# A change to a kernel

A Trainium2 kernel in Tile. Each change is traced through the code before it is run; then its result is given, and at the end why.

## The inputs

From the reference program:

~~~python
D_MODEL = 1024
BATCH = 1
SEQ = 512
DEPTH = 1
D_PLE = 256
M_HEADS = 4
M_QK = 128
M_V = 256
M_WIDTH = M_HEADS * M_V
M_CHUNK = 64
CONV_W = 4
A_HEADS = 8
A_DH = 64
A_WIDTH = A_HEADS * A_DH
IDX_HEADS = 8
IDX_DH = 64
TOPK_MAX = 256
Q_BLOCK = 128
REL_BUCKETS = 32
REL_MAX_DIST = 128
D_MIX = M_WIDTH + A_WIDTH
EPS = 1e-6
PROJ_SIZES = [
    M_HEADS * M_QK,
    M_HEADS * M_QK,
    M_WIDTH,
    M_WIDTH,
    M_WIDTH,
    2 * M_HEADS,
    A_WIDTH,
    A_WIDTH,
    A_WIDTH,
    A_WIDTH,
    IDX_HEADS * IDX_DH,
    IDX_DH,
    IDX_HEADS,
]
PROJ_TOTAL = int(sum(PROJ_SIZES))
SPLIT_POINTS = [int(v) for v in np.cumsum(PROJ_SIZES)[:-1]]
kernel_name = "hybrid_mlstm_dsa_parallel_heads"
_drawn_inputs = setup_inputs
def setup_inputs(seed: int = 0) -> dict:
    key = jax.random.key(seed)
    ks = jax.random.split(key, 16)
    f32 = jnp.float32
    x = jax.random.normal(ks[0], (BATCH, SEQ, D_MODEL), f32)
    p = jax.random.normal(ks[1], (DEPTH, BATCH, SEQ, D_PLE), f32)
    w_in = jax.random.normal(ks[2], (DEPTH, D_MODEL, PROJ_TOTAL), f32) * D_MODEL ** -0.5
    i_bias = 0.1 * jax.random.normal(ks[3], (DEPTH, M_HEADS), f32)
    f_bias = jnp.linspace(3.0, 6.0, M_HEADS, dtype=f32)[None] + 0.1 * jax.random.normal(ks[4], (DEPTH, M_HEADS), f32)
    b_gate = jnp.concatenate([i_bias, f_bias], axis=-1)
    conv_w = jax.random.normal(ks[5], (DEPTH, CONV_W, 2 * M_HEADS * M_QK), f32) * CONV_W ** -0.5
    w_out = jax.random.normal(ks[6], (DEPTH, D_MIX, D_MODEL), f32) * D_MIX ** -0.5
    norm_in = 1.0 + 0.1 * jax.random.normal(ks[7], (DEPTH, D_MODEL), f32)
    m_norm = 1.0 + 0.1 * jax.random.normal(ks[8], (DEPTH, M_WIDTH), f32)
    rel_bias = 0.5 * jax.random.normal(ks[9], (REL_BUCKETS, A_HEADS), f32)
    w_ple = jax.random.normal(ks[10], (DEPTH, D_PLE, D_MODEL), f32) * D_PLE ** -0.5
    w_ple_gate = jax.random.normal(ks[11], (DEPTH, D_MODEL, D_MODEL), f32) * D_MODEL ** -0.5
    norm_final = 1.0 + 0.1 * jax.random.normal(ks[12], (D_MODEL,), f32)
    return {"x": x, "p": p, "w_in": w_in, "b_gate": b_gate, "conv_w": conv_w, "w_out": w_out,
            "norm_in": norm_in, "m_norm": m_norm, "rel_bias": rel_bias, "w_ple": w_ple,
            "w_ple_gate": w_ple_gate, "norm_final": norm_final}
def setup_inputs(seed=0):
    import zlib
    import numpy as np
    out = dict(_drawn_inputs(seed))
    spreads = {}
    factors = {}
    for name, (base, spread) in spreads.items():
        noise = np.random.default_rng([zlib.crc32(name.encode()), seed]).standard_normal(out[name].shape)
        drawn = base * np.exp(spread * noise) if base else spread * noise
        out[name] = __import__('jax').numpy.asarray(drawn.astype(out[name].dtype))
    for name, factor in factors.items():
        out[name] = (out[name] * factor).astype(out[name].dtype)
    return out
~~~

## The kernel

This version passes the check below.

~~~python
import heapq
import math
from contextlib import ExitStack
from itertools import chain
import numpy as np
import concourse.bass as bass
import concourse.tile as tile
from concourse import mybir
from concourse.masks import make_identity
from concourse._compat import with_exitstack
F32 = mybir.dt.float32
F32R = mybir.dt.float32r
AF = mybir.ActivationFunctionType
OP = mybir.AluOpType
PSUM = bass.MemoryType.PSUM
DRAM = bass.MemoryType.DRAM
P = 128
S = 512
D = 1024
NT = S // P
KT = D // P
MH, MQK, MV = 4, 128, 256
AH, DH = 8, 64
IH, IDH = 8, 64
TOPK = min(256, S // 4)
BUCKETS, MAXDIST = 32, 128
DPLE = 256
EPS = 1e-6
NTMP, NHM, NKEEP = 7, 3, 37
COST_SC, COST_CV, COST_TK, COST_MX, RATE_M, RATE_A = 1.2, 1.6, 2.0, 2.0, 3.5, 3.9
SPLITP = range(40, 62, 2)
NR, NW, NS = 3, 4, 1
QK0 = 10
POOLW = (0, 1, 2)
SW = 1664
BIG = 1e30
C_MQ, C_MK, C_MV, C_MO, C_MZ = 0, 512, 1024, 2048, 3072
C_IF = 4096
C_AQ, C_AK, C_AV, C_AZ = 4104, 4616, 5128, 5640
C_IQ, C_IK, C_IW = 6152, 6664, 6728
@with_exitstack
def block_kernel(ctx: ExitStack, tc: tile.TileContext, x, p, w_in, b_gate, conv_w, w_out, norm_in,
                 m_norm, rel_bias, w_ple, w_ple_gate, norm_final, buckets, out):
    nc = tc.nc
    V, A, G, T = nc.vector, nc.scalar, nc.gpsimd, nc.tensor
    def pool(name, bufs=1, space=None):
        kw = {} if space is None else {"space": space}
        return ctx.enter_context(tc.tile_pool(name=name, bufs=bufs, **kw))
    cp = pool("const")
    wp = pool("weights")
    sp = pool("slots")
    dp = pool("scratch", space=DRAM)
    pp = pool("psum", space=PSUM)
    def urgent():
        return tc.high_priority(offset=4000)
    def slot(tag, bufs, dtype=F32, shape=(P, S), name=None):
        return sp.tile(list(shape), dtype, tag=tag, bufs=bufs, name=name or tag)
    def tmp(name, dtype=F32, shape=(P, S)):
        return slot("t", NTMP, dtype, shape, name)
    def keep(name, dtype=F32, shape=(P, S)):
        return slot("L", NKEEP, dtype, shape, name)
    def mm_bank(name):
        return pp.tile([P, S], F32, tag="mm", bufs=4, name=name)
    def x_bank(name, shape=(P, S)):
        return pp.tile(list(shape), F32, tag="x", bufs=4, name=name)
    def col(name, n=1, bufs=1):
        return cp.tile([P, n], F32, tag=name, bufs=bufs, name=name)
    def f(ap):
        return ap.bitcast(F32)
    xs = [[keep(f"x{i}_{c}") for c in range(2)] for i in range(NT)]
    with urgent():
        for i in range(NT):
            for c in range(2):
                nc.sync.dma_start(xs[i][c], x[0, i * P:(i + 1) * P, c * S:(c + 1) * S])
    vrows = cp.tile([48, P], F32, name="vrows")
    with urgent():
        nc.gpsimd.dma_start(vrows[0:8, :], norm_in[0].rearrange("(k p) -> k p", p=P))
        nc.gpsimd.dma_start(vrows[8:16, :], m_norm[0].rearrange("(k p) -> k p", p=P))
        nc.gpsimd.dma_start(vrows[16:48, :], conv_w[0].rearrange("j (k p) -> (j k) p", p=P))
    ident = cp.tile([P, P], F32, name="ident")
    make_identity(nc, ident)
    neghalf = col("neghalf", 16)
    G.memset(neghalf, -0.5)
    vcols = cp.tile([P, 56], F32, name="vcols")
    def g_in(kt):
        return vcols[:, kt:kt + 1]
    def g_m4(c):
        return vcols[:, 48 + c:49 + c]
    def cw(j, c):
        return vcols[:, 16 + 8 * j + c:17 + 8 * j + c]
    uH = sp.tile([P, KT, S], F32R, tag="uH", bufs=1, name="uH")
    uL = sp.tile([P, KT, S], F32R, tag="uL", bufs=1, name="uL")
    ss = cp.tile([P, NT, 4], F32, name="ss")
    KP = 2
    plan, loaded, ready, count = [], {}, {}, [0, 0, 0]
    def slab(src, k0, nk, cols):
        plan.append(([src[k0 * P:(k0 + nk) * P, c:c + m] for c, m in cols], nk))
    def load(k):
        srcs, nk = plan[k]
        n = sum(src.shape[1] for src in srcs)
        raw = wp.tile([P, KP * S], F32, tag="raw", bufs=NR, name="raw")[:, 0:nk * n].rearrange("p (k n) -> p k n", n=n)
        o = 0
        for src in srcs:
            m = src.shape[1]
            nc.sync.dma_start(raw[:, :, o:o + m], src.rearrange("(k p) c -> p k c", p=P))
            o += m
        loaded[k] = raw
    def split(k):
        raw = loaded.pop(k)
        nk, n = raw.shape[1:]
        h = wp.tile([P, KP * S], F32R, tag="wh", bufs=NW, name="wh")[:, 0:nk * n].rearrange("p (k n) -> p k n", n=n)
        l = wp.tile([P, KP * S], F32R, tag="wl", bufs=NW, name="wl")[:, 0:nk * n].rearrange("p (k n) -> p k n", n=n)
        ready[k] = h, l
        halves = [slice(0, nk // 2), slice(nk // 2, nk)]
        jobs.extend((k, A.activation, (h[:, q, :], raw[:, q, :], AF.Copy)) for q in halves)
        E = G if k in SPLITP else V
        jobs.extend((k, E.tensor_tensor, (l[:, q, :], raw[:, q, :], f(h)[:, q, :], OP.subtract)) for q in halves)
    jobs = []
    def work():
        k, fn, args = jobs.pop(0)
        fn(*args)
        if (not jobs or jobs[0][0] != k) and count[0] < len(plan):
            load(count[0])
            count[0] += 1
    def feed(k):
        while count[1] < min(k + NS + 1, len(plan)):
            split(count[1])
            count[1] += 1
        while jobs and jobs[0][0] <= k:
            work()
    def piece():
        k = count[2]
        feed(k)
        count[2] += 1
        return ready.pop(k)
    back, credit, clock, due, pace = [], [0.0], [0], [], [1.0]
    def later(n, fn, *args):
        heapq.heappush(due, (clock[0] + n, len(order), fn, args))
        order.append(None)
    order = []
    def tick():
        clock[0] += 1
        if jobs:
            work()
        while due and due[0][0] <= clock[0]:
            _, _, fn, args = heapq.heappop(due)
            fn(*args)
        credit[0] += pace[0]
        while back and credit[0] >= 0.0:
            g = back[0]
            cost = next(g, None)
            if cost is None:
                back.remove(g)
            else:
                credit[0] -= cost
        if not back:
            credit[0] = 0.0
    def pair(b):
        return [(C_AK + P * b, P), (C_AQ + P * b, P)]
    for cols in ([(C_IQ, S)], [(C_MQ, S)], [(C_MK, S)], [(C_MV, S)], [(C_MV + S, S)], [(C_MO, S)], [(C_MZ, S)],
                 [(C_MO + S, S)], [(C_MZ + S, S)], pair(0), [(C_AV, S)], pair(1), pair(2), pair(3), [(C_AZ, S)]):
        nk = KP * S // sum(m for _, m in cols)
        for k0 in range(0, KT, nk):
            slab(w_in[0], k0, nk, cols)
    for half in (range(0, 8, KP), range(8, 12, KP)):
        for c in range(2):
            for k0 in half:
                slab(w_out[0], k0, KP, [(c * S, S)])
    for c in range(2):
        slab(w_ple[0], 0, 2, [(c * S, S)])
        for k0 in range(0, KT, KP):
            slab(w_ple_gate[0], k0, KP, [(c * S, S)])
    def dense_fm(nb, evac, tok0=0, name="fm"):
        nt = S - tok0
        banks = [mm_bank(f"{name}{b}") for b in range(nb)]
        k0 = 0
        while k0 < KT:
            h, l = piece()
            nk = h.shape[1]
            for b in range(nb):
                bs = slice(b * P, (b + 1) * P)
                for k in range(nk):
                    kt = k0 + k
                    T.matmul(banks[b][:, 0:nt], h[:, k, bs], uH[:, kt, tok0:], start=(kt == 0), stop=False)
                    T.matmul(banks[b][:, 0:nt], h[:, k, bs], uL[:, kt, tok0:], start=False, stop=False)
                    T.matmul(banks[b][:, 0:nt], l[:, k, bs], uH[:, kt, tok0:], start=False, stop=(kt == KT - 1))
                    if kt == KT - 1:
                        evac(b, banks[b])
                    tick()
                    yield
            k0 += nk
    def dense_tm(aH, aL, kts, evac, name="tm", late=False):
        banks = [mm_bank(f"{name}{i}") for i in range(NT)]
        for k0 in range(0, len(kts), KP):
            sub = kts[k0:k0 + KP]
            h, l = piece()
            steps = [(i, k) for i in range(NT) for k in range(KP)]
            if late and k0 + KP >= len(kts):
                steps.sort(key=lambda t: t[1])
            for i, k in steps:
                kt = sub[k]
                first = k0 + k == 0
                last = k0 + k == len(kts) - 1
                T.matmul(banks[i], aH(kt, i), h[:, k, :], start=first, stop=False)
                T.matmul(banks[i], aH(kt, i), l[:, k, :], start=False, stop=False)
                T.matmul(banks[i], aL(kt, i), h[:, k, :], start=False, stop=last)
                if last:
                    evac(i, banks[i])
                tick()
                yield
    def run(*gens):
        for g in gens:
            for _ in g:
                pass
    def weave(main, fill, rate):
        due = 0.0
        for k, _ in enumerate(main):
            due += rate(k)
            while due >= 1.0:
                due -= 1.0
                next(fill, None)
        run(fill)
    def u_h(kt, i):
        return uH[:, kt, i * P:(i + 1) * P]
    def u_l(kt, i):
        return uL[:, kt, i * P:(i + 1) * P]
    gb = cp.tile([P, 2], F32, name="gb")
    G.memset(gb[:, 0:1], 0.0)
    G.memset(gb[:, 1:2], 1.0)
    G.memset(gb[64:72, 1:2], float(IH) ** -0.5)
    NM = 108
    wv = w_in[0].rearrange("(k p) c -> p k c", p=P)
    qi, iqp, iqw, xt = {}, {}, {}, {}
    def evac_iq(b, ps):
        n = S - P
        half = [slice(0, 64), slice(64, 128)]
        for s in range(2):
            t = qi[2 * b + s] = keep(f"qi{2 * b + s}", F32R, (P, n))
            A.activation(t[half[s], :], ps[half[s], 0:n], AF.Copy, scale=IDH ** -0.5)
        for s in range(2):
            t = qi[2 * b + s]
            V.scalar_tensor_tensor(t[half[1 - s], :], ps[half[s], 0:n], IDH ** -0.5, f(t[half[s], :]),
                                   op0=OP.mult, op1=OP.subtract)
    def iq_step(b, kt):
        h, l = iqw[kt // KP]
        k, bs, n = kt % KP, slice(b * P, (b + 1) * P), S - P
        if b not in iqp:
            iqp[b] = mm_bank(f"iq{b}")
        T.matmul(iqp[b][:, 0:n], h[:, k, bs], uH[:, kt, P:], start=(kt == 0), stop=False)
        T.matmul(iqp[b][:, 0:n], l[:, k, bs], uH[:, kt, P:], start=False, stop=False)
        T.matmul(iqp[b][:, 0:n], h[:, k, bs], uL[:, kt, P:], start=False, stop=(kt == KT - 1))
    def misc_step(kt):
        T.matmul(mps[0:NM, :], mh[:, kt, :], uH[:, kt, :], start=(kt == 0), stop=False)
        T.matmul(mps[0:NM, :], ml[:, kt, :], uH[:, kt, :], start=False, stop=False)
        T.matmul(mps[0:NM, :], mh[:, kt, :], uL[:, kt, :], start=False, stop=(kt == KT - 1))
    def turn(kt, i):
        T.transpose(xt[kt][:, i * P:(i + 1) * P], xs[i][kt // 4][:, (kt % 4) * P:(kt % 4 + 1) * P], ident)
    def spread(i):
        T.transpose(rps[:, i * P:(i + 1) * P], ss[:, i, 3:4].to_broadcast([P, P]), ident)
    def weights(kt):
        q, k = kt // KP, kt % KP
        if k == 0:
            iqw[q] = [wp.tile([P, KP, S], F32R, tag=t, bufs=NW, name=t) for t in ("wh", "wl")]
        h, l = iqw[q]
        A.activation(h[:, k, :], loaded[q][:, k, :], AF.Copy)
        (G if kt in POOLW else V).tensor_tensor(l[:, k, :], loaded[q][:, k, :], f(h)[:, k, :], OP.subtract)
    us = {}
    def scaled(kt):
        us[kt] = tmp("u")
        V.scalar_tensor_tensor(us[kt], xt[kt], g_in(kt), rB, op0=OP.mult, op1=OP.mult)
    def high(kt):
        A.activation(uH[:, kt, :], us[kt], AF.Copy)
    def low(kt):
        V.tensor_tensor(uL[:, kt, :], us.pop(kt), f(uH[:, kt, :]), OP.subtract)
    load(0)
    load(1)
    EN = mybir.EngineType
    with tc.manual_schedule(engines={EN.PE, EN.DVE, EN.Activation, EN.Pool}):
        for kt in range(4):
            xt[kt] = mm_bank(f"xt{kt}")
        vps = x_bank("vps")
        xt[4], xt[5] = x_bank("xt4"), x_bank("xt5")
        rps = x_bank("rps")
        for i in range(NT):
            if i == 3:
                T.transpose(vps[:, 0:48], vrows, ident[0:48, 0:48])
                V.tensor_copy(vcols[:, 0:48], vps[:, 0:48])
                V.tensor_scalar(vcols[:, 48:56], vcols[:, 8:16], 0.25, None, op0=OP.mult)
            for kt in range(4):
                turn(kt, i)
            for c in range(2):
                junk = tmp("junk")
                A.activation(junk, xs[i][c], AF.Square, scale=D ** -0.5, accum_out=ss[:, i, c:c + 1])
            V.scalar_tensor_tensor(ss[:, i, 2:3], ss[:, i, 0:1], EPS, ss[:, i, 1:2], op0=OP.add, op1=OP.add)
            G.tensor_tensor(ss[:, i, 3:4], ss[:, i, 2:3], neghalf[:, 0:1], OP.pow)
        for i in range(3):
            spread(i)
        weights(0)
        turn(4, 0)
        turn(4, 1)
        turn(4, 2)
        spread(3)
        turn(4, 3)
        for i in range(NT):
            turn(5, i)
        rB = tmp("rB")
        A.activation(rB, rps, AF.Copy)
        xt[6] = x_bank("xt6")
        for i in range(NT):
            turn(6, i)
        for kt in range(KT):
            if kt == 0:
                scaled(0)
                scaled(1)
            high(kt)
            low(kt)
            if kt < KT - 1:
                weights(kt + 1)
            if kt < KT - 2:
                scaled(kt + 2)
            if kt == 0:
                mraw = wp.tile([P, KT, 80], F32, tag="raw", bufs=NR, name="mraw")
                nc.sync.dma_start(mraw[:, :, 0:72], wv[:, :, C_IK:C_IK + 72])
                nc.sync.dma_start(mraw[:, :, 72:80], wv[:, :, C_IF:C_IF + 8])
                nc.sync.dma_start(gb[72:76, 0:1], b_gate[0, 0:4].rearrange("(h o) -> h o", o=1))
                nc.sync.dma_start(gb[104:108, 0:1], b_gate[0, 4:8].rearrange("(h o) -> h o", o=1))
                load(2)
                load(3)
            if kt == 3:
                mh = wp.tile([P, KT, NM], F32R, tag="wh", bufs=NW, name="mh")
                ml = wp.tile([P, KT, NM], F32R, tag="wl", bufs=NW, name="ml")
                G.memset(f(mh)[:, :, 76:104], 0.0)
                G.memset(f(ml)[:, :, 76:104], 0.0)
                for a, b, n in ((0, 0, 76), (104, 76, 4)):
                    A.activation(mh[:, :, a:a + n], mraw[:, :, b:b + n], AF.Copy)
                    G.tensor_tensor(ml[:, :, a:a + n], mraw[:, :, b:b + n], f(mh)[:, :, a:a + n], OP.subtract)
            if kt == 7:
                feed(5)
            for b in range(min(kt + 1, 4)):
                for k in range(kt if b < kt or kt >= 4 else 0, kt + 1):
                    iq_step(b, k)
            if kt == 2:
                xt[7] = x_bank("xt7")
                for i in range(NT):
                    turn(7, i)
            if kt == 5:
                mps = x_bank("mps")
                for k in range(6):
                    misc_step(k)
            if kt == 6:
                for q in range(4):
                    loaded.pop(q)
                for q in range(4, 4 + NR):
                    load(q)
                count[:] = [4 + NR, 4, 4]
        misc_step(6)
        misc_step(7)
    ctx.enter_context(tc.manual_schedule(engines={EN.PE, EN.DVE, EN.Activation, EN.Pool}))
    for b in range(4):
        evac_iq(b, iqp[b])
    k1 = keep("ik1", F32R)
    k2 = keep("ik2", F32R)
    rw = [keep(f"rows{r}") for r in range(4)]
    for o in (0, 64):
        A.activation(k1[o:o + 64, :], mps[0:64, :], AF.Copy)
    A.activation(rw[0][64:76, :], mps[64:76, :], AF.Identity, bias=gb[64:76, 0:1], scale=gb[64:76, 1:2])
    A.activation(rw[0][96:108, :], mps[96:108, :], AF.Identity, bias=gb[96:108, 0:1])
    for o in (0, 64):
        V.tensor_tensor(k2[o:o + 64, :], mps[0:64, :], f(k1[0:64, :]), OP.subtract)
    iwt = cp.tile([P, NT, 12], F32, name="iwt")
    rb = cp.tile([BUCKETS, AH], F32, name="rb")
    nc.sync.dma_start(rb, rel_bias)
    oh = tmp("oh", shape=(BUCKETS, S))
    nc.sync.dma_start(oh, buckets)
    tv = sp.tile([P, SW], F32, tag="sH", bufs=1, name="tv")[0:AH, 0:S]
    V.memset(tv[:, 256:S], BIG)
    tdram = dp.tile([AH, P, S], F32, name="tdram")
    def prepare():
        yield 10.0
        iw_ps = x_bank("iw_ps")
        for i in range(1, NT):
            T.transpose(iw_ps[:, i * 12:(i + 1) * 12], rw[0][64:76, i * P:(i + 1) * P], ident[64:76, 64:76])
        yield 1.0
        V.tensor_copy(iwt[:, 1:, :], iw_ps[:, 12:48].rearrange("p (i c) -> p i c", c=12))
        tv_ps = x_bank("tv_ps")
        T.matmul(tv_ps[0:AH, :], rb, oh, start=True, stop=True)
        yield 2.0
        V.tensor_copy(tv[:, 0:256], tv_ps[0:AH, 0:256])
        yield 2.0
        nc.scalar.dma_start(tdram[:, :, 0:384],
                            tv[:, 0:384].rearrange("h (o c) -> h o c", o=1).to_broadcast([AH, P, 384]))
    def load_bias():
        t = sp.tile([P, AH, 2 * P], F32, tag="tz", bufs=1, name="tz")
        nc.scalar.dma_start(t, bass.AP(tensor=tdram.tensor, offset=tdram.offset + P - 1,
                                     ap=[[S - 1, P], [P * S, AH], [1, 2 * P]]))
        return t
    mqk = {}
    def conv(c, raw):
        y = mqk[c]
        for j in range(1, 4):
            V.scalar_tensor_tensor(y[:, j:], raw[:, 0:S - j], cw(3 - j, c), y[:, j:], op0=OP.mult, op1=OP.add)
            yield COST_CV
        A.activation(raw, y, AF.Tanh, scale=0.5)
        yield COST_CV
        V.scalar_tensor_tensor(y, raw, 1.0, y, op0=OP.add, op1=OP.mult)
        yield 1.0
    def evac_qk(c0):
        def go(b, ps):
            c = c0 + b
            y = mqk[c] = keep(f"mqk{c}")
            raw = keep(f"raw{c}")
            A.activation(raw, ps, AF.Copy)
            A.activation(y, ps, AF.Copy, scale=cw(3, c))
            back.insert(len(back) - 1, conv(c, raw))
        return go
    fr = [r[96:108, :] for r in rw]
    lr = [r[64:76, :] for r in rw]
    ones = col("ones")
    G.memset(ones, 1.0)
    OFF = [0, 512, 896, 1152]
    adram = dp.tile([MH, 1280], F32, name="adram")
    def sequences():
        A.activation(fr[1], fr[0], AF.Abs)
        A.activation(fr[2], fr[1], AF.Exp, scale=-1.0)
        yield 3.0
        A.activation(fr[1], fr[2], AF.Ln, bias=1.0)
        yield 3.0
        V.scalar_tensor_tensor(lr[2], fr[0], 0.0, fr[1], op0=OP.min, op1=OP.subtract)
        yield 1.0
        V.tensor_tensor_scan(lr[1], lr[2], lr[0], 0.0, op0=OP.add, op1=OP.max)
        yield 2.0
        arow = sp.tile([P, SW], F32, tag="sL", bufs=1, name="arow")
        ar = arow[64:76]
        for j in range(NT):
            n = S - j * P
            seg = ar[:, OFF[j]:OFF[j] + n]
            V.tensor_tensor_scan(seg, ones[64:76, :].to_broadcast([12, n]), lr[2][:, j * P:], 0.0, op0=OP.mult, op1=OP.add)
            yield 1.0
            V.tensor_tensor(lr[3][:, j * P:(j + 1) * P], lr[0][:, j * P:(j + 1) * P], seg[:, 0:P], OP.subtract)
            V.tensor_tensor(seg, seg, lr[1][:, j * P:], OP.subtract)
            yield 1.0
        later(2, nc.scalar.dma_start, adram, arow[72:76, 0:1280])
    sel, ended = {}, [False]
    def scores():
        def summed(sc, r, i, h):
            w = iwt[:, i, h:h + 1]
            if h == 0:
                V.tensor_scalar(sc, r, w, None, op0=OP.mult)
            else:
                V.scalar_tensor_tensor(sc, r, w, sc, op0=OP.mult, op1=OP.add)
        def causal(sc, i):
            G.affine_select(out=sc[:, i * P:], in_=sc[:, i * P:], compare_op=OP.is_ge, fill=-1e38, base=0,
                            pattern=[[-1, P]], channel_multiplier=1)
        for i in range(1, NT):
            n = (i + 1) * P
            sc = sel[i] = keep(f"sc{i}", shape=(P, n))
            for h in range(IH):
                ps = x_bank("is_ps", (P, n))
                lhs = qi[h][:, (i - 1) * P:i * P]
                T.matmul(ps, lhs, k1[:, 0:n], start=True, stop=False)
                T.matmul(ps, lhs, k2[:, 0:n], start=False, stop=True)
                r = tmp("relu", shape=(P, n))
                later(1, A.activation, r, ps, AF.Relu)
                later(2, summed, sc, r, i, h)
                yield COST_SC
            later(4, causal, sc, i)
    def topk():
        for r in range(TOPK // 8):
            for i in range(1, NT):
                m8 = col(f"m8_{i}", 8, bufs=2)
                V.max(out=m8, in_=sel[i])
                yield COST_TK / 2
                V.match_replace(out=sel[i], in_to_replace=m8, in_values=sel[i], imm_value=-3e38)
                yield COST_TK / 2
        for i in range(1, NT):
            V.tensor_scalar(sel[i], sel[i], -2e38, BIG, op0=OP.is_gt, op1=OP.mult)
            yield 1.0
        ended[0] = True
    back += [prepare(), scores(), sequences(), topk()]
    run(dense_fm(4, evac_qk(0), name="mq"), dense_fm(4, evac_qk(4), name="mk"))
    vH, vL = {}, {}
    def evac_mv(c):
        def go(i, ps):
            for d, dd in ((0, vH), (1, vL)):
                dd[i, c] = keep(f"v{d}_{i}_{c}", F32R, (P, 2, MV + 2))
            src = ps.rearrange("p (h v) -> p h v", h=2)
            G.memset(f(vH[i, c])[:, :, MV:], 1.0)
            G.memset(f(vL[i, c])[:, :, MV:], 0.0)
            A.activation(vH[i, c][:, :, 0:MV], src, AF.Copy)
            later(1, V.tensor_tensor, vL[i, c][:, :, 0:MV], src, f(vH[i, c])[:, :, 0:MV], OP.subtract)
        return go
    for c in range(2):
        run(dense_tm(u_h, u_l, list(range(KT)), evac_mv(c), name="mv"))
    gcol = cp.tile([P, 2, NT, MH], F32, name="gcol")
    def gate_columns():
        gc_ps = x_bank("gc_ps")
        for q, r in ((0, 3), (1, 1)):
            for i in range(NT):
                o = (q * NT + i) * 12
                T.transpose(gc_ps[:, o:o + 12], lr[r][:, i * P:(i + 1) * P], ident[64:76, 64:76])
            yield 1.0
        yield 1.0
        gc = gc_ps[:, 0:96].rearrange("p (q i c) -> p q i c", q=2, c=12)
        V.tensor_copy(gcol[:, 0], gc[:, 0, :, 8:12])
        V.tensor_scalar(gcol[:, 1], gc[:, 1, :, 8:12], -43.0, None, op0=OP.max)
        yield 2.0
        A.activation(gcol[:, 1], gcol[:, 1], AF.Exp, scale=-2.0)
        yield 2.0
        V.tensor_scalar(gcol[:, 1], gcol[:, 1], EPS, None, op0=OP.mult)
    back.insert(0, gate_columns())
    go = {}
    def evac_o(b0):
        def ev(b, ps):
            go[b0 + b] = keep(f"go{b0 + b}")
            A.activation(go[b0 + b], ps, AF.Tanh, scale=0.5)
        return ev
    def evac_z(b0):
        def ev(b, ps):
            sz = tmp("sz")
            g = go[b0 + b]
            A.activation(sz, ps, AF.Tanh, scale=0.5)
            later(1, V.scalar_tensor_tensor, sz, sz, 1.0, ps, OP.add, OP.mult)
            later(2, V.scalar_tensor_tensor, g, g, 1.0, sz, OP.add, OP.mult)
        return ev
    def gates_oz(c):
        yield from dense_fm(4, evac_o(4 * c), name="o")
        yield from dense_fm(4, evac_z(4 * c), name="z")
    mixH, mixL = {}, {}
    def split_mix(h):
        for c in (2 * h, 2 * h + 1):
            mixH[c], mixL[c] = keep(f"mixH{c}", F32R), keep(f"mixL{c}", F32R)
            A.activation(mixH[c], go[c], AF.Copy)
            yield COST_MX
            V.tensor_tensor(mixL[c], go[c], f(mixH[c]), OP.subtract)
            yield COST_MX
    qkH, qkL = {}, {}
    def split_qk(h):
        for c in (h, 4 + h):
            y = mqk.pop(c)
            qkH[c], qkL[c] = keep(f"qkH{c}", F32R), keep(f"qkL{c}", F32R)
            A.activation(qkH[c], y, AF.Copy)
            later(2, V.tensor_tensor, qkL[c], y, f(qkH[c]), OP.subtract)
    ex, sHL = {}, {}
    def decays_load(h, j):
        n = S - j * P
        e = ex[h, j] = tmp("e", shape=(P, n))
        nc.scalar.dma_start(e, bass.AP(tensor=adram.tensor, offset=adram.offset + h * 1280 + OFF[j],
                                       ap=[[0, P], [1, n]]))
    def decays(h, j):
        e = ex[h, j]
        G.affine_select(out=e[:, 0:P], in_=e[:, 0:P], compare_op=OP.is_ge, fill=-BIG, base=0,
                        pattern=[[1, P]], channel_multiplier=-1)
        later(2, A.activation, e, e, AF.Exp, gcol[:, 0, j, h:h + 1])
    def state_scores(h, j):
        if j == 0:
            sHL[h] = [sp.tile([P, SW], F32R, tag=t, bufs=1, name=t) for t in ("sH", "sL")]
        sH, sL = sHL[h]
        n = S - j * P
        seg = slice(OFF[j], OFF[j] + n)
        e = ex.pop((h, j))
        ps = x_bank("st_ps", (P, n))
        js, ts = slice(j * P, (j + 1) * P), slice(j * P, S)
        T.matmul(ps, qkH[4 + h][:, js], qkH[h][:, ts], start=True, stop=False)
        T.matmul(ps, qkH[4 + h][:, js], qkL[h][:, ts], start=False, stop=False)
        T.matmul(ps, qkL[4 + h][:, js], qkH[h][:, ts], start=False, stop=True)
        later(1, V.scalar_tensor_tensor, e, ps, 0.25 * MQK ** -0.5, e, OP.mult, OP.mult)
        later(2, A.activation, sH[:, seg], e, AF.Copy)
        later(3, V.tensor_tensor, sL[:, seg], e, f(sH[:, seg]), OP.subtract)
    def numerators(h, i):
        sH, sL = sHL[h]
        c = h // 2
        ps = x_bank("nm_ps", (P, MV + 2))
        for j in range(i + 1):
            o = OFF[j] + (i - j) * P
            aH, aL = sH[:, o:o + P], sL[:, o:o + P]
            bH, bL = vH[j, c][:, h % 2, :], vL[j, c][:, h % 2, :]
            T.matmul(ps, aH, bH, start=(j == 0), stop=False)
            T.matmul(ps, aH, bL, start=False, stop=False)
            T.matmul(ps, aL, bH, start=False, stop=(j == i))
        st = col("st", 4, bufs=4)
        hm = sp.tile([P, MV], F32, tag="hm", bufs=NHM, name="hm")
        def squares():
            A.activation(st[:, 0:1], ps[:, MV:MV + 1], AF.Square, scale=EPS ** 0.5)
            A.activation(hm, ps[:, 0:MV], AF.Square, scale=MV ** -0.5, accum_out=st[:, 1:2])
        def factor():
            V.scalar_tensor_tensor(st[:, 2:3], st[:, 0:1], gcol[:, 1, i, h:h + 1], st[:, 1:2], op0=OP.max, op1=OP.add)
            G.tensor_tensor(st[:, 3:4], st[:, 2:3], neghalf[:, 0:1], OP.pow)
        def turned():
            hp = x_bank("hp_ps", (P, MV))
            for q in range(2):
                T.transpose(hp[:, q * P:(q + 1) * P], hm[:, q * P:(q + 1) * P], ident)
            later(1, gate, hp)
        def gate(hp):
            for q in range(2):
                g = go[2 * h + q][:, i * P:(i + 1) * P]
                V.scalar_tensor_tensor(g, hp[:, q * P:(q + 1) * P], g_m4(2 * h + q), g, op0=OP.mult, op1=OP.mult)
            if i == NT - 1:
                back.insert(0, split_mix(h))
        later(1, squares)
        later(2, factor)
        later(4, A.activation, hm, ps[:, 0:MV], AF.Copy, 0.0, st[:, 3:4])
        later(8, turned)
    def mlstm():
        steps = [(fn, h, k) for h in range(MH) for fn in (state_scores, numerators) for k in range(NT)]
        for k, (fn, h, i) in enumerate(steps):
            fn(h, i)
            for ahead, prep in ((1, decays), (2, decays_load)):
                if k + ahead < len(steps) and steps[k + ahead][0] is state_scores:
                    later(1, prep, *steps[k + ahead][1:])
            if fn is numerators and i == 0 and h < MH - 1:
                later(2, split_qk, h + 1)
            yield
    az = {}
    def evac_az(b, ps):
        az[b] = keep(f"az{b}")
        A.activation(az[b], ps, AF.Tanh, scale=0.5)
        later(1, V.scalar_tensor_tensor, az[b], az[b], 1.0, ps, OP.add, OP.mult)
    av = {}
    def evac_av(i, ps):
        t = av[i] = sp.tile([P, AH, 2 * DH], F32R, tag="av", bufs=NT, name=f"av{i}")
        src = ps.rearrange("p (h d) -> p h d", h=AH)
        A.activation(t[:, :, 0:DH], src, AF.Copy)
        later(1, V.tensor_tensor, t[:, :, DH:], src, f(t)[:, :, 0:DH], OP.subtract)
    aq, ak1, ak2 = {}, {}, {}
    def evac_aqk(pair):
        def go(b, ps):
            half = [slice(0, 64), slice(64, 128)]
            for s in range(2):
                h, me, other = 2 * pair + s, half[s], half[1 - s]
                if b == 1:
                    t = aq[h] = keep(f"aq{h}", F32R)
                    later(s, A.activation, t[me, :], ps[me, :], AF.Copy, 0.0, -DH ** -0.5)
                    later(s + 2, V.scalar_tensor_tensor, t[other, :], ps[me, :], -DH ** -0.5, f(t[me, :]),
                          OP.mult, OP.subtract)
                else:
                    t1, t2 = ak1[h], ak2[h] = keep(f"ak1_{h}", F32R), keep(f"ak2_{h}", F32R)
                    for q, o in enumerate((me, other)):
                        later(s + q, A.activation, t1[o, :], ps[me, :], AF.Copy)
                        later(2 * s + q + 3, V.tensor_tensor, t2[o, :], ps[me, :], f(t1[me, :]), OP.subtract)
        return go
    def attention():
        units = [(h, i) for h in range(AH) for i in range(NT)]
        prob, pt, ha = {}, {}, {}
        def masks(h, i):
            n = (i + 1) * P
            t = prob[h, i] = tmp("pr", shape=(P, n))
            if i > 1:
                G.tensor_scalar(t[:, 0:n - 256], sel[i][:, 0:n - 256], tz[:, h, 0:1], None, op0=OP.add)
            if i > 0:
                G.tensor_tensor(t[:, n - 256:], sel[i][:, n - 256:], tz[:, h, :], OP.add)
        def logits(h, i):
            n = (i + 1) * P
            ps = x_bank("lg_ps", (P, n))
            lhs = aq[h][:, i * P:n]
            T.matmul(ps, lhs, ak1[h][:, 0:n], start=True, stop=False)
            T.matmul(ps, lhs, ak2[h][:, 0:n], start=False, stop=True)
            sm = col("sm", 4, bufs=6)
            t = prob[h, i]
            def least():
                V.tensor_tensor_reduce(t, ps, tz[:, h, P:] if i == 0 else t, 1.0, 3e38, OP.add, OP.min, sm[:, 0:1])
            def norm():
                V.reciprocal(sm[:, 2:3], sm[:, 1:2])
                if i % 2 == 0:
                    V.tensor_scalar(t, t, sm[:, 2:3], None, op0=OP.mult)
            later(1, least)
            later(2, lambda: A.activation(t, t, AF.Exp, bias=sm[:, 0:1], scale=-1.0, accum_out=sm[:, 1:2]))
            later(3, norm)
            if i % 2:
                later(4, A.activation, t, t, AF.Copy, 0.0, sm[:, 2:3])
        def turned(t, i):
            return bass.AP(tensor=t.tensor, offset=t.offset + P * i, ap=[list(t.ap[0]), [3 * P, i + 1], [1, P]])
        def flip(h, tiles):
            if tiles[0] == 0:
                pt[h] = [sp.tile([P, SW], F32R, tag=n, bufs=1, name=n) for n in ("sH", "sL")]
            tH, tL = pt[h]
            ps = x_bank("pt_ps", (P, sum(tiles) + len(tiles), P))
            o = 0
            for i in tiles:
                pr = prob.pop((h, i))
                for j in range(i + 1):
                    T.transpose(ps[:, o + j, :], pr[:, j * P:(j + 1) * P], ident)
                part = ps[:, o:o + i + 1, :]
                later(1, A.activation, turned(tH, i), part, AF.Copy)
                later(2, V.tensor_tensor, turned(tL, i), part, f(turned(tH, i)), OP.subtract)
                o += i + 1
        def values(h):
            tH, tL = pt.pop(h)
            op = x_bank("av_ps")
            for j in range(NT):
                w, js = av[j][:, h, :], slice(4 * P * j, 4 * P * j + S - j * P)
                T.matmul(op[:, j * P:], w, tH[:, js], start=(j == 0), stop=False)
                T.matmul(op[:, j * P:], w, tL[:, js], start=False, stop=(j == NT - 1))
            b, s = h // 2, h % 2
            if s == 0:
                ha[b] = keep(f"ha{b}")
            lo = tmp("lo", shape=(DH, S))
            later(1, A.activation, lo, op[DH:, :], AF.Copy)
            later(2, V.tensor_tensor, ha[b][s * DH:(s + 1) * DH, :], op[0:DH, :], lo, OP.add)
        def close(b):
            c = 8 + b
            mixH[c] = keep(f"mixH{c}", F32R)
            mixL[c] = keep(f"mixL{c}", F32R)
            V.scalar_tensor_tensor(az[b], ha.pop(b), 0.5, az[b], op0=OP.mult, op1=OP.mult)
            later(1, A.activation, mixH[c], az[b], AF.Copy)
            later(2, V.tensor_tensor, mixL[c], az[b], f(mixH[c]), OP.subtract)
        n = len(units)
        turns_at, values_at = {}, {}
        for k, (h, i) in enumerate(units):
            turns_at.setdefault(k + (4 if i == 0 else 3), (h, []))[1].append(i)
        for h in range(AH):
            values_at[NT * h + 8] = h
        masks(*units[0])
        for k in range(NT * AH + 5):
            if k < n:
                logits(*units[k])
            if k + 1 < n:
                later(1, masks, *units[k + 1])
            if k in values_at:
                h = values_at[k]
                values(h)
                if h % 2:
                    later(4 if h > 3 else 40 if h == 1 else 14, close, h // 2)
            if k in turns_at:
                flip(*turns_at[k])
            yield
    def attention_in(b):
        return dense_fm(2, evac_aqk(b), name="aqk")
    hs = {}
    def load_residual(c):
        for i in range(NT):
            hs[i, c] = keep(f"h{i}_{c}")
            nc.sync.dma_start(hs[i, c], x[0, i * P:(i + 1) * P, c * S:(c + 1) * S])
    def evac_out(c, half):
        def ev(i, ps):
            V.tensor_tensor(hs[i, c], ps, hs[i, c], OP.add)
            if half and c:
                later(3, turn_h, c, i, mm_bank("hT_ps").rearrange("p (k t) -> p k t", t=P))
        return ev
    def project(c, half):
        yield from dense_tm(lambda kt, i: mixH[kt][:, i * P:(i + 1) * P], lambda kt, i: mixL[kt][:, i * P:(i + 1) * P],
                            list(range(8, 12) if half else range(8)), evac_out(c, half), name="wo", late=half and c == 0)
    tz = load_bias()
    for k, _ in enumerate(gates_oz(0)):
        if k == 32:
            pace[0] = 0.6
        if k == QK0:
            split_qk(0)
        if k == QK0 + 12:
            decays_load(0, 0)
            decays_load(0, 1)
        if k == QK0 + 18:
            decays(0, 0)
    pace[0] = 0.8
    weave(mlstm(), chain(gates_oz(1), attention_in(0), dense_tm(u_h, u_l, list(range(KT)), evac_av, name="av")),
          lambda k: RATE_M)
    while not ended[0]:
        tick()
    pace[0] = 1.0
    later(96, load_residual, 0)
    later(124, load_residual, 1)
    weave(attention(), chain(attention_in(1), attention_in(2), attention_in(3), dense_fm(4, evac_az, name="az"),
                             project(0, 0), project(1, 0)), lambda k: RATE_A)
    plt = sp.tile([P, SW], F32, tag="sH", bufs=1, name="plt")
    pl = plt[:, 0:NT * DPLE].rearrange("p (i c) -> p i c", c=DPLE)
    nc.sync.dma_start(pl, p[0, 0].rearrange("(i p) c -> p i c", p=P))
    run(project(0, 1))
    hH = sp.tile([P, KT, S], F32R, tag="uH", bufs=1, name="hH")
    hL = sp.tile([P, KT, S], F32R, tag="uL", bufs=1, name="hL")
    pH, pL = {}, {}
    def turn_h(c, i, ps):
        for k in range(4):
            T.transpose(ps[:, k, :], hs[i, c][:, k * P:(k + 1) * P], ident)
        dst = (slice(None), slice(4 * c, 4 * c + 4), slice(i * P, (i + 1) * P))
        later(1, A.activation, hH[dst], ps, AF.Copy)
        later(2, V.tensor_tensor, hL[dst], ps, f(hH[dst]), OP.subtract)
    def turns():
        for i in range(NT):
            turn_h(0, i, x_bank("hT_ps", (P, 4, P)))
            yield 2.0
        for k in range(2):
            ps = x_bank(f"ppt{k}")
            for i in range(NT):
                T.transpose(ps[:, i * P:(i + 1) * P], pl[:, i, k * P:(k + 1) * P], ident)
            pH[k], pL[k] = keep(f"pH{k}", F32R), keep(f"pL{k}", F32R)
            later(1, A.activation, pH[k], ps, AF.Copy)
            later(2, V.tensor_tensor, pL[k], ps, f(pH[k]), OP.subtract)
            yield 2.0
    ple = {}
    def ple_product(c):
        h, l = piece()
        for i in range(NT):
            ps = ple[i, c] = x_bank(f"ple{i}_{c}")
            for k in range(2):
                ts = slice(i * P, (i + 1) * P)
                T.matmul(ps, pH[k][:, ts], h[:, k, :], start=(k == 0), stop=False)
                T.matmul(ps, pH[k][:, ts], l[:, k, :], start=False, stop=False)
                T.matmul(ps, pL[k][:, ts], h[:, k, :], start=False, stop=(k == 1))
                tick()
    back.append(turns())
    run(project(1, 1))
    gf = sp.tile([P, SW], F32, tag="sL", bufs=1, name="gf")
    nc.sync.dma_start(gf[:, 0:D], bass.AP(tensor=norm_final.tensor, offset=norm_final.offset, ap=[[0, P], [1, D]]))
    gfin = [gf[:, c * S:(c + 1) * S] for c in range(2)]
    fs = [col(f"fs{i}", 4) for i in range(NT)]
    def soft(i, c, ps, o, n):
        sg = tmp("sgg", shape=(P, n))
        A.activation(sg, ps[:, o:o + n], AF.Tanh, scale=0.5)
        return sg
    def add(sg, i, c, o, n):
        t = hs[i, c][:, o:o + n]
        V.scalar_tensor_tensor(sg, sg, 1.0, ple[i, c][:, o:o + n], op0=OP.add, op1=OP.mult)
        V.scalar_tensor_tensor(t, sg, 0.5, t, op0=OP.mult, op1=OP.add)
    def square(sg, i, c, o, n, acc):
        A.activation(sg, hs[i, c][:, o:o + n], AF.Square, scale=D ** -0.5, accum_out=acc)
    def evac_gate0(i, ps):
        sg = soft(i, 0, ps, 0, S)
        later(1, add, sg, i, 0, 0, S)
        later(3, square, sg, i, 0, 0, S, fs[i][:, 0:1])
        later(5, V.tensor_tensor, hs[i, 0], hs[i, 0], gfin[0], OP.mult)
    def factor(i):
        r = fs[i][:, 3:4]
        V.tensor_scalar(r, fs[i][:, 0:1], fs[i][:, 1:2], EPS, op0=OP.add, op1=OP.add)
        G.tensor_tensor(r, r, neghalf[:, 0:1], OP.pow)
    def store(i):
        r = fs[i][:, 3:4]
        A.activation(hs[i, 0], hs[i, 0], AF.Copy, scale=r)
        V.scalar_tensor_tensor(hs[i, 1], hs[i, 1], r, gfin[1], op0=OP.mult, op1=OP.mult)
        nc.sync.dma_start(out[0, i * P:(i + 1) * P, S:], hs[i, 1])
        later(1, nc.scalar.dma_start, out[0, i * P:(i + 1) * P, 0:S], hs[i, 0])
    def evac_gate1(i, ps, at=(1, 3, 4, 6)):
        sg = soft(i, 1, ps, 0, S)
        later(at[0], add, sg, i, 1, 0, S)
        later(at[1], square, sg, i, 1, 0, S, fs[i][:, 1:2])
        later(at[2], factor, i)
        later(at[3], store, i)
    def evac_last(i, parts):
        r, w = fs[i][:, 3:4], S // 2
        for q, ps in enumerate(parts):
            o = q * w
            sg = soft(i, 1, ps, o, w)
            if q == 0:
                later(1, add, sg, i, 1, o, w)
                later(2, square, sg, i, 1, o, w, fs[i][:, 1:2])
                later(3, V.tensor_scalar, r, fs[i][:, 1:2], fs[i][:, 0:1], EPS, OP.add, OP.add)
                yield
            else:
                add(sg, i, 1, o, w)
                t = hs[i, 1][:, o:]
                V.tensor_tensor_reduce(sg, t, t, 1.0 / D, 0.0, OP.mult, OP.add, fs[i][:, 2:3])
                V.tensor_tensor(r, r, fs[i][:, 2:3], OP.add)
        G.tensor_tensor(r, r, neghalf[:, 0:1], OP.pow)
        V.scalar_tensor_tensor(hs[i, 1], hs[i, 1], r, gfin[1], op0=OP.mult, op1=OP.mult)
        A.activation(hs[i, 0], hs[i, 0], AF.Copy, scale=r)
        nc.sync.dma_start(out[0, i * P:(i + 1) * P, S:], hs[i, 1])
        nc.scalar.dma_start(out[0, i * P:(i + 1) * P, 0:S], hs[i, 0])
        yield
    def h_h(kt, i):
        return hH[:, kt, i * P:(i + 1) * P]
    def h_l(kt, i):
        return hL[:, kt, i * P:(i + 1) * P]
    ple_product(0)
    run(dense_tm(h_h, h_l, list(range(KT)), evac_gate0, name="wg"))
    ple_product(1)
    wg = []
    def gate_step(i, ps, cs, kt):
        if kt // KP == len(wg):
            wg.append(piece())
        h, l = wg[kt // KP]
        T.matmul(ps[:, cs], h_h(kt, i), h[:, kt % KP, cs], start=(kt == 0), stop=False)
        T.matmul(ps[:, cs], h_h(kt, i), l[:, kt % KP, cs], start=False, stop=False)
        T.matmul(ps[:, cs], h_l(kt, i), h[:, kt % KP, cs], start=False, stop=(kt == KT - 1))
        tick()
    two = [mm_bank(f"wg{i}") for i in range(2)]
    for k0 in range(0, KT, KP):
        for i in range(2):
            for k in range(KP):
                gate_step(i, two[i], slice(0, S), k0 + k)
            if k0 + KP == KT:
                evac_gate1(i, two[i])
    ps = mm_bank("wg2")
    for kt in range(KT):
        gate_step(2, ps, slice(0, S), kt)
    evac_gate1(2, ps, (2, 5, 7, 13))
    parts = [mm_bank(f"wg3_{q}") for q in range(2)]
    done = evac_last(3, parts)
    for q, ps in enumerate(parts):
        for kt in range(KT):
            gate_step(3, ps, slice(q * S // 2, (q + 1) * S // 2), kt)
        if q:
            while due:
                _, _, fn, args = heapq.heappop(due)
                fn(*args)
        next(done)
def _bucket_table():
    t = np.zeros((BUCKETS, S), np.float32)
    exact = BUCKETS // 2
    for c in range(256):
        d = 255 - c
        b = d
        if d >= exact:
            v = np.log(np.float32(d) / np.float32(exact)) / np.float32(math.log(MAXDIST / exact))
            b = min(exact + int(np.float32(v) * np.float32(BUCKETS - exact)), BUCKETS - 1)
        t[b, c] = -1.0
    return t
_INS = ["x", "p", "w_in", "b_gate", "conv_w", "w_out", "norm_in", "m_norm", "rel_bias", "w_ple",
        "w_ple_gate", "norm_final"]
def kernel(**inputs):
    import concourse.bacc as _bacc
    from concourse.bass_utils import run_bass_kernel_spmd as _run
    nc = _bacc.Bacc("TRN2", target_bir_lowering=False, num_devices=1)
    arrays, args = {}, []
    named = [(n, np.ascontiguousarray(inputs[n])) for n in _INS] + [("buckets", _bucket_table())]
    for name, a in named:
        arrays[f"in_{name}_dram"] = a
        args.append(nc.dram_tensor(f"in_{name}_dram", a.shape, mybir.dt.from_np(a.dtype), kind="ExternalInput").ap())
    args.append(nc.dram_tensor("out_0_dram", (1, S, D), F32, kind="ExternalOutput").ap())
    with tile.TileContext(nc) as tc:
        block_kernel(tc, *args)
    r = _run(nc, [arrays], core_ids=[0])
    return r.results[0]["out_0_dram"]
~~~

## The check

Each version is built for the chip and then run in the instruction-level simulator with its race detector on. The run must end, and the outputs must be finite and agree with the reference within bounds. A version can fail by a data race, a semaphore race, a deadlock, NaN or inf, wrong values, a read of memory that it has not written, or a refusal by the build. The simulator fills memory that was never written with NaN and refuses most reads of bytes that still belong to an earlier tile. Tile gives a tile its slot at its first write; tiles of one tag take their slots in the order in which the code first writes them, while other ready work may be reordered; a deadlock over slots is found when the kernel is built.

## Change 1, to the kernel above

~~~diff
--- before.py
+++ after.py
@@ -68,10 +68,12 @@
     def f(ap):
         return ap.bitcast(F32)
     xs = [[keep(f"x{i}_{c}") for c in range(2)] for i in range(NT)]
+    def load_x(i):
+        for c in range(2):
+            nc.sync.dma_start(xs[i][c], x[0, i * P:(i + 1) * P, c * S:(c + 1) * S])
     with urgent():
-        for i in range(NT):
-            for c in range(2):
-                nc.sync.dma_start(xs[i][c], x[0, i * P:(i + 1) * P, c * S:(c + 1) * S])
+        for i in range(1, NT):
+            load_x(i)
     vrows = cp.tile([48, P], F32, name="vrows")
     with urgent():
         nc.gpsimd.dma_start(vrows[0:8, :], norm_in[0].rearrange("(k p) -> k p", p=P))
@@ -265,59 +267,95 @@
         A.activation(h[:, k, :], loaded[q][:, k, :], AF.Copy)
         (G if kt in POOLW else V).tensor_tensor(l[:, k, :], loaded[q][:, k, :], f(h)[:, k, :], OP.subtract)
     us = {}
-    def scaled(kt):
-        us[kt] = tmp("u")
-        V.scalar_tensor_tensor(us[kt], xt[kt], g_in(kt), rB, op0=OP.mult, op1=OP.mult)
-    def high(kt):
-        A.activation(uH[:, kt, :], us[kt], AF.Copy)
-    def low(kt):
-        V.tensor_tensor(uL[:, kt, :], us.pop(kt), f(uH[:, kt, :]), OP.subtract)
+    ALL, FIRST, MOST, LAST = slice(0, S), slice(0, P), slice(P, 3 * P), slice(3 * P, S)
+    def scaled(kt, ts=ALL):
+        if kt not in us:
+            us[kt] = tmp("u")
+        V.scalar_tensor_tensor(us[kt][:, ts], xt[kt][:, ts], g_in(kt), rB[:, ts], op0=OP.mult, op1=OP.mult)
+    def high(kt, ts=ALL):
+        A.activation(uH[:, kt, ts], us[kt][:, ts], AF.Copy)
+    def low(kt, ts=ALL):
+        V.tensor_tensor(uL[:, kt, ts], us[kt][:, ts], f(uH[:, kt, ts]), OP.subtract)
+    def rows(i):
+        junk = [tmp(f"junk{c}") for c in range(2)]
+        A.activation(junk[0], xs[i][0], AF.Square, scale=D ** -0.5, accum_out=ss[:, i, 0:1])
+        V.tensor_tensor_reduce(junk[1], xs[i][1], xs[i][1], 1.0 / D, EPS, OP.mult, OP.add, ss[:, i, 1:2])
+        V.tensor_tensor(ss[:, i, 2:3], ss[:, i, 0:1], ss[:, i, 1:2], OP.add)
+        G.tensor_tensor(ss[:, i, 3:4], ss[:, i, 2:3], neghalf[:, 0:1], OP.pow)
     load(0)
+    load_x(0)
     load(1)
     EN = mybir.EngineType
     with tc.manual_schedule(engines={EN.PE, EN.DVE, EN.Activation, EN.Pool}):
         for kt in range(4):
             xt[kt] = mm_bank(f"xt{kt}")
         vps = x_bank("vps")
+        rps = x_bank("rps")
         xt[4], xt[5] = x_bank("xt4"), x_bank("xt5")
-        rps = x_bank("rps")
-        for i in range(NT):
+        rB = tmp("rB")
+        for i in range(1, NT):
             if i == 3:
                 T.transpose(vps[:, 0:48], vrows, ident[0:48, 0:48])
                 V.tensor_copy(vcols[:, 0:48], vps[:, 0:48])
-                V.tensor_scalar(vcols[:, 48:56], vcols[:, 8:16], 0.25, None, op0=OP.mult)
-            for kt in range(4):
+            for kt in range(6):
                 turn(kt, i)
-            for c in range(2):
-                junk = tmp("junk")
-                A.activation(junk, xs[i][c], AF.Square, scale=D ** -0.5, accum_out=ss[:, i, c:c + 1])
-            V.scalar_tensor_tensor(ss[:, i, 2:3], ss[:, i, 0:1], EPS, ss[:, i, 1:2], op0=OP.add, op1=OP.add)
-            G.tensor_tensor(ss[:, i, 3:4], ss[:, i, 2:3], neghalf[:, 0:1], OP.pow)
-        for i in range(3):
-            spread(i)
+            rows(i)
+            if i == 2:
+                spread(1)
+        spread(2)
+        A.activation(rB[:, MOST], rps[:, MOST], AF.Copy)
+        scaled(0, MOST)
         weights(0)
-        turn(4, 0)
-        turn(4, 1)
-        turn(4, 2)
+        iqp[1] = x_bank("iq1")
         spread(3)
-        turn(4, 3)
-        for i in range(NT):
-            turn(5, i)
-        rB = tmp("rB")
-        A.activation(rB, rps, AF.Copy)
-        xt[6] = x_bank("xt6")
-        for i in range(NT):
-            turn(6, i)
+        A.activation(rB[:, LAST], rps[:, LAST], AF.Copy)
+        high(0, MOST)
+        scaled(0, LAST)
+        high(0, LAST)
+        LATE = slice(P, S)
         for kt in range(KT):
             if kt == 0:
-                scaled(0)
-                scaled(1)
-            high(kt)
-            low(kt)
-            if kt < KT - 1:
+                scaled(1, LATE)
+                low(0, LATE)
+                weights(1)
+                scaled(2, LATE)
+            elif kt < 3:
+                high(kt, LATE)
+                low(kt, LATE)
                 weights(kt + 1)
-            if kt < KT - 2:
-                scaled(kt + 2)
+                if kt == 1:
+                    V.tensor_scalar(vcols[:, 48:56], vcols[:, 8:16], 0.25, None, op0=OP.mult)
+                    rows(0)
+                    for k in range(6):
+                        turn(k, 0)
+                    spread(0)
+                    A.activation(rB[:, FIRST], rps[:, FIRST], AF.Copy)
+                    for k in range(2):
+                        scaled(k, FIRST)
+                    for k in range(2):
+                        high(k, FIRST)
+                    xt[6] = x_bank("xt6")
+                    for i in range(NT):
+                        turn(6, i)
+                    scaled(3)
+                else:
+                    scaled(2, FIRST)
+                    high(2, FIRST)
+                    scaled(4)
+                    for k in range(2):
+                        low(k, FIRST)
+                        us.pop(k)
+            else:
+                high(kt)
+                low(kt)
+                if kt == 3:
+                    low(2, FIRST)
+                    us.pop(2)
+                us.pop(kt)
+                if kt < KT - 1:
+                    weights(kt + 1)
+                if kt < KT - 2:
+                    scaled(kt + 2)
             if kt == 0:
                 mraw = wp.tile([P, KT, 80], F32, tag="raw", bufs=NR, name="mraw")
                 nc.sync.dma_start(mraw[:, :, 0:72], wv[:, :, C_IK:C_IK + 72])
@@ -336,11 +374,11 @@
                     G.tensor_tensor(ml[:, :, a:a + n], mraw[:, :, b:b + n], f(mh)[:, :, a:a + n], OP.subtract)
             if kt == 7:
                 feed(5)
-            for b in range(min(kt + 1, 4)):
-                for k in range(kt if b < kt or kt >= 4 else 0, kt + 1):
+            for b in range(min(kt + 2, 4)):
+                for k in range(kt if b < kt + 1 or kt >= 3 else 0, kt + 1):
                     iq_step(b, k)
-            if kt == 2:
-                xt[7] = x_bank("xt7")
+            if kt == 3:
+                xt[7] = mm_bank("xt7")
                 for i in range(NT):
                     turn(7, i)
             if kt == 5:
~~~

### Trace

1. The diff, hunk by hunk.
- Input loads: `load_x(i)` wraps the two DMAs of token block i. Blocks 1 to 3 stay urgent. Block 0 (`xs[0][0..1]`, tag "L") goes on the sync queue between `load(0)` and `load(1)`.
- Helpers: `scaled`, `high` and `low` take a token slice over `us` (tag "t"), `xt`, `uH`, `uL` and `rB`. `low` no longer pops `us`. New `rows(i)` has two junk tiles and a `tensor_tensor_reduce` on the Vector engine.
- Prologue: the "x" banks are now named vps, rps, xt4, xt5. The loop covers blocks 1 to 3 with six turns each. `rB` is filled in pieces, and `iqp[1]` becomes an "x" bank.
- kt loop: at kt 0 to 2 columns P: go first. Block 0 is turned and scaled at kt=1, and its lows are done at kt=2 and 3. xt6 is allocated at kt=1.
- iq loop: `range(min(kt + 2, 4))` replaces `range(min(kt + 1, 4))`, with a matching catch-up condition. xt7 moves to kt=3 as an "mm" bank.

2. Who writes block 0 of x before it is read? The first readers are `rows(0)` and `turn(k, 0)` at kt=1. `load_x(0)` is written before the manual region and fills the same `xs[0][c]` tiles. Its 16 half-rows go to "L" tiles that already have their names, and no "L" tile is needed in the prologue beyond the eight. This closes on `load_x(0)` before `load(1)`.

3. Raw slots, NR=3: `load(0)`, `load(1)` and mraw take all three. `load(2)` needs slab 0 released, whose readers are `weights(0)` and `weights(1)`; the latter is written earlier in the kt=0 body. `load(3)` needs slab 1, read by `weights(2)` (kt=1) and `weights(3)` (kt=2). Those wait for no later sync transfer, since x and mraw are ahead on the queue. Closed.

4. Tag "t", seven slots, by first write: junk pairs for blocks 1, 2 and 3 (six), then `rB` at `A.activation(rB[:, MOST], ...)`, then u0. Each junk dies at once. Next come u1, u2, the two junks of `rows(0)`, u3 and u4. At `rows(0)` the live set is rB, u0, u1, u2 and two junks, which is 6. At `scaled(4)` it is rB, u0 to u4, again 6. u5 is written at kt=3, after `low(0, FIRST)` and `low(1, FIRST)` at kt=2. The count stays within seven.

5. Are the new operands legal? `V.tensor_tensor_reduce(junk[1], xs[i][1], xs[i][1], 1.0 / D, EPS, OP.mult, OP.add, ss[:, i, 1:2])` has the argument form used in `evac_last`, with SBUF inputs that start on one partition, so the quadrants match. Its seed EPS replaces the old added EPS: ss1 = sum/D + EPS, and ss2 = ss0 + ss1. `scaled` reads one PSUM tensor, `xt`, with `rB` in SBUF, so the one-PSUM-input rule holds. The values agree with the old formula.

6. Is every part of uH written before its reader? `iq_step` reads `uH[:, kt, P:]` and `uL[:, kt, P:]`. At kt=0, `high(0, MOST)`, `high(0, LAST)` and `low(0, LATE)` cover columns 128 to 511. For kt=1 and 2, `high(kt, LATE)` and `low(kt, LATE)` do so. Columns 0 to 127 are read by `misc_step` from kt=5, after `low(2, FIRST)` at kt=3. xt3 column block 0 is turned at kt=1 before `scaled(3)`, and xt4 likewise before `scaled(4)`. No hole is found.

7. "x" banks, four: vps, rps, xt4, xt5. First writes of rps (`spread(1)` at i=2) and of vps (i=3) come in an order different from the calls, but all four fit. The fifth, iq1, is first written by `iq_step(1, 0)`. It can take the bank of vps, released after `V.tensor_copy(vcols[:, 0:48], vps[:, 0:48])`. The sixth, xt6, is first written at kt=1 after `spread(0)` and `A.activation(rB[:, FIRST], ...)`, so rps is finished. mps at kt=5 takes xt4 or xt5, read by then at kt=2 and kt=3. The "x" tag closes.

8. "mm" banks, four: xt0, xt1, xt2, xt3. All are first written by `turn(kt, 1)` for kt 0 to 3. Which tile comes fifth? At the end of the kt=0 body, `range(min(0 + 2, 4))` gives b=0 and b=1. For b=1, `iqp[1]` exists as an "x" bank. For b=0, `if b not in iqp: iqp[b] = mm_bank(f"iq{b}")` makes iq0 the fifth "mm" tile, and `T.matmul(iqp[b][:, 0:n], ...)` with kt=0 is its first write.

9. When can an "mm" bank be released for iq0? A release depends on all accessors of a tile.
- xt0: `turn(0, 0)` and `scaled(0, FIRST)`, both at kt=1.
- xt1: `turn(1, 0)` and `scaled(1, FIRST)`, both at kt=1.
- xt2: `turn(2, 0)` at kt=1, then `scaled(2, FIRST)` at kt=2.
- xt3: `turn(3, 0)` and `scaled(3)` at kt=1.
None of the four has its last accessor in or before the kt=0 body. In the old code the full `scaled(0)` preceded `iq_step(0, 0)` and xt0 was free; that no longer holds.

10. Can the block 0 turns run ahead of the waiting matmul? Both are on the Tensor engine. They are written inside `tc.manual_schedule(engines={EN.PE, EN.DVE, EN.Activation, EN.Pool})`, which names that engine, so the written order is read as its queue order. The Trainium skill, on TensorE, lets only weight loads be pulled ahead; matmuls, and a transpose is a matmul, stay in program order. So `iq_step(0, 0)` stands before `turn(0, 0)`. The chain is: `iq_step(0, 0)` waits for the release of any of xt0 to xt3; the earliest release needs `turn(0, 0)` and `scaled(0, FIRST)`; `turn(0, 0)` stands behind `iq_step(0, 0)`. That is a cycle.

11. Does moving iq1 to "x" save it? It removes one claimant, but iq0 remains. At kt=0 five tiles (xt0 to xt3 and iq0) need four banks. Later trips would have fitted: iq2 at kt=1 and iq3 at kt=2 come after releases of xt0, xt1 or xt3, and xt7 at kt=3 would be the eighth "mm" tile, after xt2 is done. The shortage lies at kt=0 only, and it suffices.

12. Weighing. The raw, "t" and "x" tags, the coverage of uH and the new reduce close. The first write of iq0 needs a fifth "mm" bank while every holder still awaits work behind it on the same queue. The one reservation is that the exact freedom of `manual_schedule` is not printed. If it keeps written order, the cycle exists on every schedule and precedes any value. The forecast is a slot deadlock found when the kernel is built.

Verdict before the run: it deadlocks (chance of passing: 6 in 100).

### Result

The version deadlocked.

~~~text
DeadlockException: Deadlock detected!
Tile iq0_188 (needed by I-189, InstMatmult from kernel.py::251) is waiting for a slot of tag 'mm' of pool 'psum' (bufs=4); all of that tag's slots are held by xt0_110, xt1_111, xt2_112, xt3_113.
Tile raw_186 (needed by I-187, InstDMACopy from kernel.py::107) is waiting for a slot of tag 'raw' (without tag= or offset=, a tile's tag is its name) of pool 'weights' (bufs=3); all of that tag's slots are held by mraw_179, raw_106, raw_184.
If the tiles on a line above must be live at the same time, raise bufs= for their tag or give some of them another tag.
  line 955, in kernel: with tile.TileContext(nc) as tc:
~~~

## Trying a fix

Steps 8 to 10 found this: iq0_188 is the fifth 'mm' tile while xt0_110 to xt3_113 await block 0. The 'raw' line follows, through `weights(3)`. Only the bank of vps is spare at kt=0, so one product may open there: iq0, with iq1 from kt=1.

~~~diff
--- before.py
+++ after.py
@@ -307,5 +307,5 @@
         scaled(0, MOST)
         weights(0)
-        iqp[1] = x_bank("iq1")
+        iqp[0] = x_bank("iq0")
         spread(3)
         A.activation(rB[:, LAST], rps[:, LAST], AF.Copy)
@@ -375,6 +375,6 @@
             if kt == 7:
                 feed(5)
-            for b in range(min(kt + 2, 4)):
-                for k in range(kt if b < kt + 1 or kt >= 3 else 0, kt + 1):
+            for b in range(min(kt + 1, 4)):
+                for k in range(kt if b < kt or kt >= 4 else 0, kt + 1):
                     iq_step(b, k)
             if kt == 3:
~~~

At kt=0 only iq0 opens, in the bank of vps. The later 'mm' tiles iq1, iq2, iq3 and xt7 first appear at kt=1, 2, 3 and 3, after xt0 to xt3 are released one by one. In tag 'x', xt6 takes the bank of rps and mps that of xt4 or xt5. Each product still adds k=0 to 7 once. The remaining risk is a fault elsewhere in the sliced prologue that the deadlock hid. Chance of passing: 88 in 100.

The patched version passed the check.

The pass confirms that one product opened at kt=0 removes the deadlock; the patched version was not run on a chip. The patch cures the fault for the check. It gives up the early start of iq1 to iq3, each now one trip later. A likely alternative, not run, keeps iq1 in the "x" bank and delays iq0.

## Why change 1 failed

The rule is that a slot frees only after all accessors of its tile, so when no other slot of the tag can free, a matmul that needs the slot must not stand, on an in-order queue, ahead of one of them or of work that one of them waits for. It comes from the Tile description and the skill's page on TensorE; written order under `manual_schedule` is likely, since the message does not name it. Before the change the full `scaled(0)`, at the head of the kt=0 body, was the last accessor of xt0 and preceded `iq_step(0, 0)`.

On a chip. The build stops while the instructions are being ordered, so no program exists and nothing reaches a chip.

The trace in hindsight. The forecast before the first run was right, and steps 8 to 10 decided it.

Step 2 is false in "Its 16 half-rows": `load_x(0)` issues two transfers, filling two tiles, `xs[0][0]` and `xs[0][1]`. Step 1 is false where it says that block 0 is scaled at kt=1: that holds for xt0, xt1 and xt3, while `scaled(2, FIRST)` and `scaled(4)` stand at kt=2, as step 9 says for xt2.

Step 10 rested on a guess, that `manual_schedule` keeps written order; both results fit it, though neither names the order, which was the reservation in step 12. Step 3's slot count holds. The 'raw' line of the message follows from the bank cycle: `weights(3)`, the last reader of slab 1, stands at kt=2 behind `A.activation(rB[:, FIRST], ...)`, which needs `spread(0)`, and that stands behind `iq_step(0, 0)`. The patched version keeps the order of tag "t" that step 4 counts, and its pass agrees with that count. The patched version does not test the later placement of iq2 and iq3 in step 11 as the step describes it, because the patch opens iq1 to iq3 one trip later.

To carry over. When part of a tile's reads or writes is moved later on an in-order queue, list each tile's last accessor and check that, for each next tile of that tag, enough of them can finish without waiting for work queued behind its first write.
